# A change to a kernel

A Trainium2 kernel in raw Bass. Each change is traced through the code before it is run; then its result is given, and at the end why.

## The inputs

From the reference program:

~~~python
D_MODEL = 1024
BATCH = 1
SEQ = 512
DEPTH = 2
N_EVEN = (DEPTH + 1) // 2
N_ODD = DEPTH // 2
EPS = 1e-6
HG_HEADS = 4
HG_DIM = 128
HG_WIDTH = HG_HEADS * HG_DIM
HG_CHUNK = 64
MLA_HEADS = 4
MLA_Q_RANK = 256
MLA_KV_RANK = 128
MLA_NOPE = 128
MLA_ROPE = 64
MLA_V = 128
MLA_QK = MLA_NOPE + MLA_ROPE
MLA_WIDTH = MLA_HEADS * MLA_V
ATTN_BLOCK = 128
ROPE_BASE = 10000.0
IN_SPLITS = (HG_WIDTH, HG_WIDTH, HG_WIDTH, HG_WIDTH, MLA_Q_RANK, MLA_KV_RANK, MLA_ROPE)
IN_WIDTH = 4 * HG_WIDTH + MLA_Q_RANK + MLA_KV_RANK + MLA_ROPE
MIX_WIDTH = HG_WIDTH + MLA_WIDTH
S5_GROUP = 16
S5_GROUPS = D_MODEL // S5_GROUP
S5_STATE = 64
S5_CHUNK = 128
DT_MIN = 1e-3
DT_MAX = 1e-1
MEM_LEN = 256
XA_HEADS = 4
XA_DIM = D_MODEL // XA_HEADS
D_FF = 2816
CONV_W = 3
kernel_name = 'hybrid_hgrn2_mla_s5_memxattn_convffn'
~~~

The reference program's inputs, by name, type and shape:

~~~text
x: float32 [1, 512, 1024]
mem: float32 [1, 256, 1024]
positions: int32 [1, 512]
norm_mix: float32 [2, 1024]
norm_xa: float32 [2, 1024]
norm_mem: float32 [2, 1024]
norm_ffn: float32 [2, 1024]
xa_wq: float32 [2, 1024, 1024]
xa_wk: float32 [2, 1024, 1024]
xa_wv: float32 [2, 1024, 1024]
xa_wo: float32 [2, 1024, 1024]
xa_q_norm: float32 [2, 256]
xa_k_norm: float32 [2, 256]
ffn_w_up: float32 [2, 1024, 5632]
ffn_conv_w: float32 [2, 3, 5632]
ffn_conv_b: float32 [2, 5632]
ffn_w_down: float32 [2, 2816, 1024]
hg_lb_logits: float32 [2, 512]
mix_w_in: float32 [1, 1024, 2496]
hg_out_norm: float32 [1, 512]
mla_q_a_norm: float32 [1, 256]
mla_w_uq: float32 [1, 256, 768]
mla_kv_a_norm: float32 [1, 128]
mla_w_ukv: float32 [1, 128, 1024]
mla_qn_nope: float32 [1, 128]
mla_qn_rope: float32 [1, 64]
mla_kn_nope: float32 [1, 128]
mla_kn_rope: float32 [1, 64]
mix_w_out: float32 [1, 1024, 1024]
s5_lam_re: float32 [1, 64, 64]
s5_lam_im: float32 [1, 64, 64]
s5_log_dt: float32 [1, 64]
s5_b_re: float32 [1, 64, 64, 16]
s5_b_im: float32 [1, 64, 64, 16]
s5_c_re: float32 [1, 64, 16, 64]
s5_c_im: float32 [1, 64, 16, 64]
s5_d: float32 [1, 1024]
s5_w_glu_a: float32 [1, 1024, 1024]
s5_w_glu_b: float32 [1, 1024, 1024]
~~~

## The kernel

This version passes the check below. Parts that the changes do not touch are left out, as marked.

~~~python
from contextlib import ExitStack
import numpy as np
import concourse.bass as bass
from concourse import mybir
ALU = mybir.AluOpType
ACT = mybir.ActivationFunctionType
F32 = mybir.dt.float32
F32R = mybir.dt.float32r
I32 = mybir.dt.int32
I8 = mybir.dt.int8
AX = mybir.AxisListType.X
P = 128
D = 1024
T = 512
MEM = 256
DEPTH = 2
KT = D // P
# ... lines 18 to 25 left out
RING = 4
GRP = 512
# ... lines 28 to 35 left out
S5_L = 8
S5_N = T // S5_L
# ... lines 38 to 42 left out
def plan_chunks():
# ... lines 44 to 48 left out
    sizes += [("glu", 16), ("k1", 8), ("v1", 8), ("xq1", 8), ("xo1", 8)]
# ... lines 50 to 56 left out
CHUNK = plan_chunks()
PAR = {"mix": 0, "xa": 16, "mem": 32, "ffn": 48, "xq": 64, "xk": 68, "lb": 72, "hgo": 80, "qa": 84, "kva": 86,
# ... lines 59 to 62 left out
def build(nc, A, out, stop="end"):
    ctx = ExitStack()
    with ctx:
# ... lines 66 to 68 left out
        def sem(name):
            if name not in sems:
                sems[name] = ctx.enter_context(nc.semaphore(name))
            return sems[name]
        h = sb("h", [P, KT, T])
        xhi = sb("xhi", [P, KT, T], F32R)
        xlo = sb("xlo", [P, KT, T], F32R)
# ... lines 76 to 80 left out
        kx = sb("kx", [P, KT, MEM])
# ... lines 82 to 95 left out
        sq = sb("sq", [P, 2, T])
        std = sb("std", [P, 2, T])
        rstd = sb("rstd", [P, 2, T])
# ... lines 99 to 101 left out
        def view(at, *shape):
            n = int(np.prod(shape))
            assert at + n <= SCR
            v = scr[:, at:at + n]
            if len(shape) == 2:
                v = v.rearrange("p (a b) -> p a b", a=shape[0])
            return v
# ... lines 109 to 116 left out
        memT = view(10240, KT, MEM)
        posi = view(12800, 1, T)[:, 0].bitcast(I32)
        hgoff = sq[:].rearrange("p a b -> p (a b)").rearrange("p (h c) -> p h c", h=HEADS)
# ... lines 120 to 126 left out
        qx = view(0, KT, T)
# ... lines 128 to 135 left out
        it_x = view(7424, 1, P)[:, 0].bitcast(I32)
        it_lt = view(7552, 1, P)[:, 0].bitcast(I32)
        it_sh = view(7680, LEVELS + 1, P).bitcast(I32)
        otok = view(0, NT, D)
        mini = sb("mini", [P, 64])
        u5 = view(0, KT, T)
        wtr = view(4096, S5_TG, P)
        kbd = view(5120, S5_L, P)
        ca = view(6144, S5_TG, P)
        wst = view(7168, S5_TG, P)
        cosb = view(8192, S5_TG, S5_N)
        sinb = view(8704, S5_TG, S5_N)
        dec = view(9216, S5_TG, S5_N)
        pq1, pq2 = (view(9728 + 1024 * i, 2 * S5_L, 64).rearrange("p (v j) c -> p v j c", v=2) for i in range(2))
        (pw1, qw1), (pw2, qw2) = ((a[:, 0], a[:, 1]) for a in (pq1, pq2))
        sp5 = view(11776, 16, 64)
        lamn = view(12800, 2, P)
        pq_tmp = [view(5152 + 512 * i, 8, 64).rearrange("p (v j) c -> p v j c", v=2) for i in range(3)]
        rb = kx[:, 0:4, :].rearrange("p a b -> p (a b)").rearrange("p (j c) -> p j c", c=P)
        ub = kx[:, 4:6, :].rearrange("p a b -> p (a b)").rearrange("p (g n) -> p g n", g=S5_TG)
        u_dram = nc.dram_tensor("u_blocks", (KT, P, T), F32).ap()
        dsb, g5, t5, hs = (vx[:, i // 2, (i % 2) * T:(i % 2 + 1) * T] for i in range(4))
# ... lines 158 to 165 stand in the diff
        bmask = shc[:, 8:136]
        hswap = shc[:, 136:264]
        nrow = shc[:, 264:328]
        npos = shc[:, 328:392]
        glua = view(0, 4, T)
        glub = view(2048, 4, T)
        ps = [ctx.enter_context(nc.psum_tensor(f"acc{i}", [P, GRP], F32)) for i in range(8)]
        acc_ready = [sem(f"acc_ready{b}") for b in range(3)]
        acc_free = [sem(f"acc_free{b}") for b in range(4)]
        down_ready = [sem(f"down_ready{b}") for b in range(3)]
        down_free = [sem(f"down_free{b}") for b in range(4)]
        loaded = [sem(f"loaded{s}") for s in range(RING)]
        G = {}
        names = (["latent", "f", "q", "i", "g", "k0_0", "k0_1", "v0", "hg_out", "uq", "uqr", "kn", "vm", "mla_out",
                  "mix_out_0", "mix_out_1", "xq0_0", "xq0_1", "xa0_0", "xa0_1", "xo0_0", "xo0_1"]
                 + [f"up0_{i}" for i in range(11)] + ["glu_0", "glu_1", "glu_2", "glu_3"]
                 + ["k1_0", "k1_1", "v1"] + ["xq1_0", "xq1_1", "xa1_0", "xa1_1", "xo1_0", "xo1_1"]
                 + [f"up1_{i}" for i in range(11)])
        for n_, name in enumerate(names):
            G[name] = n_
        END, READY, n_ = {}, {}, 0
        for name in names:
            base = name.rsplit("_", 1)
            if name in CHUNK and name != "glu":
# ... lines 190 to 201 left out
        order = ["transposes", "norm0", "w_in", "kv0", "hg", "mla_proj", "mla", "mix_out", "xq0", "xa0", "xo0",
                 "ffn0", "s5", "glu", "kv1", "xq1", "xa1", "xo1", "ffn1", "end"]
# ... lines 204 to 206 left out
        units = {}
        state = {"u": 0, "t": 0}
        def plan_units(name, n, tiles, w):
            units[name] = []
            for _ in range(n):
                units[name].append((state["u"], state["t"], tiles, w))
                state["u"] += 1
                state["t"] += tiles
        for name, n, tiles, w in [("mix0", 1, 8, T), ("mem0", 1, 8, MEM), ("cq", 1, 2, T), ("ckv", 1, 1, T),
                                  ("xk0", 4, 2, MEM), ("hgo", 4, 1, T), ("qn", 4, 1, T), ("qr", 2, 1, T),
                                  ("kn", 4, 1, T), ("kr", 1, 1, T), ("xa0", 1, 8, T), ("xq0", 4, 2, T),
                                  ("ffn0", 1, 8, T), ("mix1", 1, 8, T), ("mem1", 1, 8, MEM), ("xk1", 4, 2, MEM),
                                  ("xa1", 1, 8, T), ("xq1", 4, 2, T), ("ffn1", 1, 8, T)]:
            plan_units(name, n, tiles, w)
        split_at, n_ = {}, 0
        for name in ["mix0", "mem0", "cq", "ckv", "xa0", "ffn0", "mem1", "xa1", "ffn1"]:
            split_at[name] = n_
            n_ += units[name][0][2]
        ATT = {"mla": 0, "xa0": 16, "xa1": 32}
        def pcol(name, i=0):
            c = PAR[name] + i
            return par[:, c:c + 1]
        block = ctx.enter_context(nc.Block())
        @block.sync
        def _(sp):
            def chunk(n, slot, src0, src1, width=GRP, split=None):
                if split is not None:
                    sp.wait_ge(sem("chunk_split"), split)
                for kk, src in enumerate((src0, src1)):
# ... lines 236 to 238 left out
                    sp.dma_start(dst, src).then_inc(loaded[slot], 16)
            def matrix(first, w, groups, col0=0, width=GRP):
                rows = w.rearrange("(k p) n -> k p n", p=P)
                def group(base, cols):
                    for c in range(4):
                        n = base + c
                        early = isinstance(n, int) and n < RING
                        chunk(n, (first + c) % RING, rows[2 * c][:, cols], rows[2 * c + 1][:, cols], width,
                              None if early else n - RING + 1)
                if groups == 1:
                    group(first, slice(col0, col0 + width))
                else:
                    with sp.Fori(0, groups) as g:
                        group(g * 4 + first, bass.ds(g * GRP + col0, GRP))
# ... lines 253 to 259 left out
            def mlp(layer):
                up = A["ffn_w_up"][layer].rearrange("(k p) (v f) -> k p v f", p=P, v=2)
                down = A["ffn_w_down"][layer].rearrange("(k p) n -> k p n", p=P)
                for third, (a, b) in enumerate(THIRDS):
                    first = CHUNK[f"up{layer}_{third}"]
                    with sp.Fori(0, b - a) as i:
# ... lines 266 to 276 left out
            sp.dma_start(xin, A["x"][0].rearrange("(t p) d -> p t d", p=P)).then_inc(sem("x_loaded"), 16)
            sp.dma_start(min_, A["mem"][0].rearrange("(t p) d -> p t d", p=P)).then_inc(sem("mem_loaded"), 16)
            r = 0
            for name in ["norm_mix", "norm_xa", "norm_mem", "norm_ffn", "xa_q_norm", "xa_k_norm", "hg_lb_logits",
                         "hg_out_norm", "mla_q_a_norm", "mla_kv_a_norm", "mla_qn_nope", "mla_kn_nope"]:
                rows = A[name].rearrange("a (b c) -> (a b) c", c=P)
                sp.dma_start(prow[r:r + rows.shape[0], 0, :], rows).then_inc(sem("par_loaded"), 16)
                r += rows.shape[0]
            for name in ["mla_qn_rope", "mla_kn_rope"]:
                for half in range(2):
                    sp.dma_start(prow[r:r + 1, 0, half * ROPE:(half + 1) * ROPE], A[name]).then_inc(
                        sem("par_loaded"), 16)
                r += 1
            sp.dma_start(prow[r:r + 8, 0, :], A["s5_d"].rearrange("a (b c) -> (a b) c", c=P)).then_inc(
                sem("par_loaded"), 16)
            cw = A["ffn_conv_w"].rearrange("a b (c d) -> (a b c) d", d=P)
            cb = A["ffn_conv_b"].rearrange("a (c d) -> (a c) d", d=P)
            sp.dma_start(prow[:, 1, :], cw[0:128]).then_inc(sem("par_loaded"), 16)
            sp.dma_start(prow[:, 2, :], cw[128:256]).then_inc(sem("par_loaded"), 16)
            sp.dma_start(prow[0:8, 3, :], cw[256:264]).then_inc(sem("par_loaded"), 16)
            sp.dma_start(prow[8:96, 3, :], cb).then_inc(sem("par_loaded"), 16)
            sp.dma_start(shc[:], A["shape_const"]).then_inc(sem("par_loaded"), 16)
            sp.dma_start(posi, A["positions"].partition_broadcast(P) if False else
                         A["positions"].broadcast_to([P, T])).then_inc(sem("pos_loaded"), 16)
            w_in = A["mix_w_in"][0]
            if on("w_in"):
                matrix(CHUNK["latent"], w_in, 1, 4 * GRP, 448)
                rows = w_in.rearrange("(k p) n -> k p n", p=P)
                for c in range(RING):
                    for kk in range(2):
                        sp.dma_start(wraw[:, c, kk, 448:512], rows[2 * c + kk][:, 4 * GRP + 384:4 * GRP + 448]
                                     ).then_inc(loaded[c], 16)
                matrix(CHUNK["f"], w_in, 1, GRP)
                matrix(CHUNK["q"], w_in, 1, 0)
                matrix(CHUNK["i"], w_in, 2, 2 * GRP)
            if on("kv0"):
                matrix(CHUNK["k0"], A["xa_wk"][0], 2)
                matrix_v(CHUNK["v0"], A["xa_wv"][0])
            if on("mla_proj"):
                uq = A["mla_w_uq"][0].rearrange("(k p) (h c) -> k p h c", p=P, h=HEADS)
                n = CHUNK["uq"]
                chunk(n, n % RING, uq[0][:, :, 0:P], uq[1][:, :, 0:P], GRP, n - RING + 1)
                chunk(n + 1, (n + 1) % RING, uq[0][:, :, P:P + ROPE], uq[1][:, :, P:P + ROPE], HEADS * ROPE,
                      n + 1 - RING + 1)
                ukv = A["mla_w_ukv"][0].rearrange("p (h v c) -> v p h c", h=HEADS, v=2)
                n = CHUNK["ukv"]
                chunk(n, n % RING, ukv[0], ukv[1], GRP, n - RING + 1)
            if on("mix_out"):
# ... lines 325 to 335 stand in the diff
                    c_im = A["s5_c_im"][0].rearrange("(i g) m p -> i (g m) p", g=S5_TG)
                    def s5_tile(i):
                        gs = bass.ds(i * S5_TG, S5_TG)
                        for dst, srcs in ((x1, (b_re, b_im)), (x2, (b_im, b_re))):
                            for half in range(2):
                                sp.dma_start(dst[half * 64:half * 64 + 64, :].rearrange("p (g m) -> p g m",
                                                                                       m=S5_M),
                                             srcs[half][:, gs, :]).then_inc(sem("s5_loaded"), 16)
                        for dst, srcs in ((cn1, (c_re, c_im)), (cn2, (c_im, c_re))):
                            for half in range(2):
                                src = srcs[half][bass.ds(i, 1)].rearrange("a p c -> (a p) c") if not isinstance(
                                    i, int) else srcs[half][i]
                                sp.dma_start(dst[:, half * 64:half * 64 + 64], src).then_inc(
                                    sem("s5_loaded"), 16)
                    def s5_inputs(i):
                        rows = u_dram[i] if isinstance(i, int) else u_dram[bass.ds(i, 1)].rearrange(
                            "a p t -> (a p) t")
                        for j in range(S5_L):
# ... lines 354 to 362 stand in the diff
                        s5_tile(i)
                        sp.wait_ge(sem("s5_d"), i)
                        s5_inputs(i)
                if layer and on("glu"):
                    sp.wait_ge(sem("s5_g"), KT)
# ... lines 368 to 375 stand in the diff
                    sp.dma_start(min_, A["mem"][0].rearrange("(t p) d -> p t d", p=P)).then_inc(
                        sem("mem_loaded"), 16)
                    matrix(CHUNK["k1"], A["xa_wk"][1], 2)
                    matrix_v(CHUNK["v1"], A["xa_wv"][1])
                if on(f"xq{layer}"):
                    matrix(CHUNK[f"xq{layer}"], A["xa_wq"][layer], 2)
                if on(f"xo{layer}"):
                    matrix(CHUNK[f"xo{layer}"], A["xa_wo"][layer], 2)
                if not layer and on("ffn0"):
                    for c, name in enumerate(["s5_lam_re", "s5_lam_im"]):
                        for half in range(2):
                            sp.dma_start(lamn[0:64, c, half * 64:half * 64 + 64], A[name][0]).then_inc(
                                sem("s5_par_loaded"), 16)
                    sp.dma_start(sp5[:, 2, :], A["s5_log_dt"].broadcast_to([P, 64])).then_inc(
                        sem("s5_par_loaded"), 16)
                if on(f"ffn{layer}"):
                    mlp(layer)
            if not on("mla_proj"):
                sp.wait_ge(sem("pos_loaded"), 16)
            if on("end"):
                o = out[0].rearrange("(t p) d -> p t d", p=P)
                for t in range(NT):
                    sp.wait_ge(sem("out_copied"), 2 * t + 2)
                    sp.dma_start(o[:, t], otok[:, t]).then_inc(sem("stored"), 16)
                sp.wait_ge(sem("stored"), 16 * NT)
        last = {"transposes": 0, "norm0": 0, "w_in": CHUNK["k0"], "kv0": CHUNK["uq"], "hg": CHUNK["uq"],
                "mla_proj": CHUNK["mix_out"], "mla": CHUNK["mix_out"], "mix_out": CHUNK["xq0"],
                "xq0": CHUNK["xo0"], "xa0": CHUNK["xo0"], "xo0": CHUNK["up0_0"], "ffn0": CHUNK["glu"], "s5": CHUNK["glu"],
                "glu": CHUNK["k1"]}.get(
                    stop, CHUNK["end"])
        @block.gpsimd
        def _(pool):
# ... lines 408 to 427 left out
            def split(n_base, slot, rounds, first_round):
# ... lines 429 to 435 left out
                pool.tensor_tensor(wlo[:, slot], wraw[:, slot], whi[:, slot].bitcast(F32), ALU.subtract).then_inc(
                    sem("chunk_split"), 1)
            def split_range(n0, n1):
                r0, r1 = max(-(-n0 // RING), 1), n1 // RING
                for n in range(n0, min(r0 * RING, n1)):
                    split(n, n % RING, n // RING, n < RING)
                if r1 > r0:
                    with pool.Fori(r0, r1) as r:
                        for slot in range(RING):
                            split(r * RING + slot, slot, r, False)
                for n in range(max(r0, r1) * RING, n1):
                    split(n, n % RING, n // RING, False)
            def s5_setup_pool(n, first=False):
                g8 = bass.ds(n * S5_TG, S5_TG)
                wide = [P, S5_TG, S5_L, S5_M]
                pool.wait_ge(sem("s5_c"), n * 2 + 2)
                if not first:
                    pool.wait_ge(sem("s5_ca"), n)
                for src, w, dst in ((y1, qw1, cap1), (y2, qw2, cap2)):
                    pool.tensor_tensor(
                        dst.rearrange("p g (j m) -> p g j m", m=S5_M),
                        src.rearrange("p (g m) -> p g m", m=S5_M).unsqueeze(2).broadcast_to(wide),
                        w[:, :, g8].rearrange("p j g -> p g j").unsqueeze(3).broadcast_to(wide),
                        ALU.mult).then_inc(sem("s5_cprod"), 1)
                shape = [P, S5_TG, S5_N]
                if not first:
                    pool.wait_ge(sem("s5_g"), n)
                pool.tensor_tensor(dec, sp5[:, 6, g8].unsqueeze(2).broadcast_to(shape),
                                   npos.unsqueeze(1).broadcast_to(shape), ALU.mult).then_inc(sem("s5_dec"), 1)
            def s5_ca_pool(n, first=False):
                pool.wait_ge(sem("s5_cprod"), n * 2 + 2)
                if not first:
                    pool.wait_ge(sem("s5_r"), n)
                pool.tensor_tensor(ca, cap1, cap2, ALU.add).then_inc(sem("s5_ca"), 1)
            def s5_lo_pool(i):
                pool.wait_ge(sem("s5_hi"), i + 1)
                i1 = slice(i, i + 1) if isinstance(i, int) else bass.ds(i, 1)
                pool.tensor_tensor(xlo[:, i1, :], yb[:, 1:2, :], xhi[:, i1, :].bitcast(F32),
# ... lines 474 to 481 stand in the diff
                        s5_setup_pool(i + 1)
# ... lines 483 to 490 stand in the diff
        def _(pe):
            def norm_mm(name, ones, start=None):
                for u, t0, tiles, w in units[name]:
                    if u >= 2:
                        pe.wait_ge(sem("norm_std"), u - 1)
                    for k in range(tiles):
                        pe.wait_ge(sem("norm_sq"), t0 + k + 1)
                        pe.matmul(ps[6 + u % 2][:, 0:w], ones[:], sq[:, (t0 + k) % 2, 0:w], start=(k == 0),
                                  stop=(k == tiles - 1)).then_inc(sem("norm_mm"), 1)
            def three(outp, w2, x2, start, stop):
                (ah, al), (bh, bl) = w2, x2
                pe.matmul(outp, ah, bh, start=start, stop=False, skip_group_check=True)
                pe.matmul(outp, ah, bl, start=False, stop=False, skip_group_check=True)
                return pe.matmul(outp, al, bh, start=False, stop=stop, skip_group_check=True)
            def xt(k, cols=slice(0, T)):
                return xhi[:, k, cols], xlo[:, k, cols]
            def wt(slot, kk, b, m=P):
                return whi[:, slot, kk, b * P:b * P + m], wlo[:, slot, kk, b * P:b * P + m]
            def group_1024(n0, g, act, slot0, split_wait=None, out_w=T):
                for c in range(4):
                    pe.wait_ge(sem("chunk_split"), n0 + (c + 1))
# ... lines 512 to 530 left out
            for k in range(KT):
# ... lines 532 to 539 left out
            for k in range(0, KT, 2):
# ... lines 541 to 549 left out
            if on("norm0"):
                norm_mm("mix0", ones_d)
            if on("w_in"):
                n0 = CHUNK["latent"]
                for c in range(4):
                    pe.wait_ge(sem("chunk_split"), n0 + c + 1)
# ... lines 556 to 568 left out
                for c in range(4):
                    pe.wait_ge(sem("chunk_split"), n0 + c + 1)
# ... lines 571 to 583 left out
                norm_mm("mem0", ones_d)
                norm_mm("cq", ones_256)
                norm_mm("ckv", ones_128)
# ... lines 587 to 590 left out
            def hg_level(level):
                for hd in range(HEADS):
                    if level == 0:
                        pe.wait_ge(acc_free[hd], G["q"] + 1)
                        pe.wait_ge(sem("hg_k"), hd + 1)
                        pe.wait_ge(sem("norm_rstd"), units["ckv"][0][0] + 1)
# ... lines 597 to 603 left out
            def kv(layer, fill=None):
# ... lines 605 to 612 left out
                for c in range(8):
                    s = (n0 + c) % RING
                    pe.wait_ge(sem("chunk_split"), n0 + c + 1)
# ... lines 616 to 629 left out
            if on("kv0"):
# ... lines 631 to 634 left out
                norm_mm("xk0", ones_256)
            if on("hg"):
                for hd in range(HEADS):
                    if hd == 0:
                        pe.wait_ge(sem("norm_rstd"), units["xk0"][3][0] + 1)
# ... lines 640 to 668 left out
                norm_mm("hgo", ones_128)
            if on("mla_proj"):
# ... lines 671 to 674 left out
                pe.wait_ge(sem("chunk_split"), n0 + 1)
# ... lines 676 to 680 left out
                pe.wait_ge(sem("chunk_split"), n0 + 2)
# ... lines 682 to 688 left out
                pe.wait_ge(sem("chunk_split"), n0 + 1)
# ... lines 690 to 701 left out
                norm_mm("qn", ones_128)
                norm_mm("qr", ones_64)
                norm_mm("kn", ones_128)
                norm_mm("kr", ones_64)
                for j in range(3):
                    pe.wait_ge(sem("norm_y"), (units["qr"][j] if j < 2 else units["kr"][0])[1] + 1)
# ... lines 708 to 768 left out
            def cross(layer):
                if on(f"xq{layer}"):
                    norm_mm(f"xa{layer}", ones_d)
# ... lines 772 to 775 left out
                    norm_mm(f"xq{layer}", ones_256)
                if on(f"xa{layer}"):
                    u, t0, _, _ = units[f"xq{layer}"][3]
                    pe.wait_ge(sem("norm_y"), t0 + 2)
# ... lines 780 to 801 left out
            def mlp(layer):
                norm_mm(f"ffn{layer}", ones_d)
                for third, (a, b) in enumerate(THIRDS):
# ... lines 805 to 814 left out
                    for half in range(2):
                        d = (layer * 3 + third) * 2 + half
                        for c in range(pairs):
                            n = n0 + half * pairs + c
                            pe.wait_ge(sem("chunk_split"), n + 1)
                            pe.wait_ge(sem("g_split"), layer * FT + 2 * (a + c) + 2)
                            for bk in range(4):
                                if c == 0 and d > 0:
                                    pe.wait_ge(down_free[bk], d)
                                for kk in range(2):
                                    k = 2 * c + kk
                                    m = three(ps[4 + bk][:], wt(n % RING, kk, bk), (ghi[:, k, :], glo[:, k, :]),
                                              k == 0, k == 2 * pairs - 1)
                                if bk == 3:
                                    m.then_inc(sem("chunk_used"), 1)
                                elif c == pairs - 1:
                                    m.then_inc(down_ready[bk], 1)
            cross(0)
            if on("ffn0"):
                pe.wait_ge(sem("s5_par_loaded"), 80)
                for c in range(2):
                    m = pe.transpose(ps[4][:, c * 64:c * 64 + 64], lamn[0:64, c, :], ident[0:64, 0:64])
                m.then_inc(sem("s5_lamT"), 1)
                mlp(0)
            if on("s5"):
# ... lines 840 to 847 stand in the diff
                    pe.transpose(ps[5][:, P:2 * P], cn2, ident[:]).then_inc(sem("s5_cT"), 1)
                def s5_setup_lags(n):
                    pe.wait_ge(sem("s5_w"), n + 1)
                    for tau in range(S5_L):
                        m = pe.matmul(ps[5 + tau // 4][:, (tau % 4) * P:(tau % 4 + 1) * P],
                                      wst.rearrange("p g c -> p (g c)")[:, tau::S5_L], y1,
                                      start=(tau % 4 == 0), stop=(tau % 4 == 3), skip_group_check=True)
                    m.then_inc(sem("s5_kb"), 1)
                def s5_setup_drive(n):
                    for g in range(S5_TG):
                        m = pe.transpose(ps[(7, 4)[g // 4]][:, (g % 4) * P:(g % 4 + 1) * P], wst[:, g, :], ident[:])
                    m.then_inc(sem("s5_wT"), 1)
                def s5_drive(i):
                    pe.wait_ge(sem("ub_loaded"), i * (16 * S5_L) + 16 * S5_L)
                    pe.wait_ge(sem("s5_wtc"), i * 2 + 2)
                    for g in range(S5_TG):
                        m = pe.matmul(ps[4][:, g * S5_N:(g + 1) * S5_N], wtr[:, g, :], ub[:, g, :],
                                      start=(g == 0), stop=(g == S5_TG - 1), skip_group_check=True)
                    m.then_inc(sem("s5_d"), 1)
                def s5_within(i):
                    pe.wait_ge(sem("s5_pre"), i + 1)
                    pe.wait_ge(sem("s5_kbd"), i * 2 + 2)
                    i1 = slice(i, i + 1) if isinstance(i, int) else bass.ds(i, 1)
                    for tau in range(S5_L):
                        n = (S5_L - tau) * S5_N
                        pe.matmul(ps[0][:, tau * S5_N:T], kbd[:, tau, :],
                                  u5[:, i1, 0:n].rearrange("p a b -> p (a b)"),
# ... lines 875 to 886 left out
                                      hs[:, g * S5_N:(g + 1) * S5_N], ca[:, g, :], start=(g % 4 == 0),
                                      stop=(g % 4 == 3), skip_group_check=True)
                    m.then_inc(sem("s5_r"), 1)
                def s5_back_to_features(i):
                    pe.wait_ge(sem("s5_rc"), i * 2 + 2)
                    for j in range(S5_L):
                        m = pe.matmul(ps[0][:, j * S5_N:(j + 1) * S5_N], rb[0:S5_N, j, :], ident[0:S5_N, 0:S5_N],
                                      start=False, stop=(j == S5_L - 1), skip_group_check=True)
                    m.then_inc(sem("s5_ysum"), 1)
                def s5_tile_pe(i, ahead):
                    s5_drive(i)
                    if ahead >= 1:
                        s5_setup_lags(i + 1)
                    s5_swap(i, 0)
                    s5_within(i)
                    s5_swap(i, 1)
                    if ahead >= 1:
                        s5_setup_drive(i + 1)
                    s5_across(i)
                    if ahead >= 2:
                        pe.wait_ge(sem("s5_kbd"), i * 2 + 4)
                        s5_setup_c(i + 2)
                    s5_back_to_features(i)
                s5_setup_c(0)
                s5_setup_lags(0)
                s5_setup_drive(0)
                pe.wait_ge(sem("s5_kbd"), 2)
                s5_setup_c(1)
                with pe.Fori(0, KT - 2) as i:
                    s5_tile_pe(i, 2)
                s5_tile_pe(KT - 2, 1)
                s5_tile_pe(KT - 1, 0)
            if on("glu"):
                pe.wait_ge(sem("s5_pre"), KT + 1)
                for g in range(4):
                    if g == 0:
                        pe.wait_ge(sem("s5_lo"), KT)
                    group_1024(CHUNK["glu"] + 4 * g, G[f"glu_{g}"], xt, CHUNK["glu"] % RING)
            if on("kv1"):
                pe.wait_ge(sem("mem_loaded"), 32)
                for k in range(0, KT, 2):
                    for kk in range(2):
                        for t in range(MT):
                            m = pe.transpose(ps[4 + k // 2][:, kk * MEM + t * P:kk * MEM + (t + 1) * P],
                                             min_[:, t, (k + kk) * P:(k + kk + 1) * P], ident[:])
                    m.then_inc(sem("in_T"), 1)
                pe.wait_ge(sem("in_copied"), 16)
                norm_mm("mem1", ones_d)
                kv(1)
                norm_mm("xk1", ones_256)
# ... lines 937 to 952 left out
        def _(act):
            def norm_act(name, src, split=None, first_wait=None, each_wait=None):
                us = units[name]
                def squares(j):
                    u, t0, tiles, w = us[j]
                    for k in range(tiles):
                        t = t0 + k
                        if each_wait:
                            act.wait_ge(*each_wait(j, k))
                        if t >= 2:
                            act.wait_ge(sem("norm_mm"), t - 1)
                        act.activation(sq[:, t % 2, 0:w], src(j, k), ACT.Square).then_inc(sem("norm_sq"), 1)
                if first_wait:
                    act.wait_ge(*first_wait)
                for j, (u, t0, tiles, w) in enumerate(us):
                    squares(j)
                    act.wait_ge(sem("norm_mm"), t0 + tiles)
                    if u >= 2:
                        act.wait_ge(sem("norm_rstd"), u - 1)
                    act.activation(std[:, u % 2, 0:w], ps[6 + u % 2][:, 0:w], ACT.Sqrt, bias=eps[:]).then_inc(
                        sem("norm_std"), 1)
                    if split:
                        s0 = split_at[name]
                        for k in range(tiles):
                            act.wait_ge(sem("norm_y"), t0 + k + 1)
                            act.activation(split(k), yb[:, (t0 + k) % 2, 0:w], ACT.Copy).then_inc(
# ... lines 979 to 1104 left out
            def out_hi(tiles, count):
                for j, (b, dst) in enumerate(tiles):
# ... lines 1107 to 1136 left out
            def mlp_act(layer):
                norm_act(f"ffn{layer}", lambda j, k: h[:, k, :], lambda k: xhi[:, k, :],
                         each_wait=lambda j, k: added(f"ffn{layer}", k))
                for third, (a, b) in enumerate(THIRDS):
# ... lines 1141 to 1156 left out
                    if layer == 0 and third == 1:
# ... lines 1158 to 1161 left out
                        act.activation(sp5[:, 6, :], sp5[:, 3, :], ACT.Exp, scale=float(S5_L)).then_inc(
# ... lines 1163 to 1168 left out
            if on("s5"):
                norm_act("mix1", lambda j, k: h[:, k, :], each_wait=lambda j, k: added("mix1", k))
# ... lines 1171 to 1184 left out
                def s5_output_act(i):
# ... lines 1186 to 1191 left out
                    act.wait_ge(sem("s5_pre"), i + 2)
                    act.activation(yb[:, 1, :].rearrange("p (n j) -> p j n", j=S5_L),
                                   yb[:, 0, :].rearrange("p (j n) -> p j n", j=S5_L),
# ... lines 1195 to 1198 left out
                with act.Fori(0, KT - 1) as i:
# ... lines 1200 to 1202 left out
                s5_drive_act(KT - 1)
                s5_output_act(KT - 1)
            if on("glu"):
# ... lines 1206 to 1233 left out
        def _(dve):
            def norm_dve(name, src, gain, hi=None, lo=None, first_wait=None, plain=None):
                for j, (u, t0, tiles, w) in enumerate(units[name]):
                    dve.wait_ge(sem("norm_std"), u + 1)
                    dve.reciprocal(rstd[:, u % 2, 0:w], std[:, u % 2, 0:w]).then_inc(sem("norm_rstd"), 1)
                    dve.wait_ge(sem("norm_rstd"), u + 1)
                    if first_wait:
                        for fw in first_wait:
                            dve.wait_ge(*fw)
                    for k in range(tiles):
                        t = t0 + k
                        if hi is None:
                            y = src(j, k)
                        else:
                            y = yb[:, t % 2, 0:w]
                            done = split_at[name] + k - (1 if k >= 2 else k)
                            if done:
                                dve.wait_ge(sem("x_split"), done)
                        dve.scalar_tensor_tensor(y, src(j, k), gain(j, k), rstd[:, u % 2, 0:w], ALU.mult,
                                                 ALU.mult).then_inc(sem("norm_y"), 1)
                        if hi is not None and k >= 1:
                            split_lo(name, k - 1, t - 1, w, hi, lo)
                    if hi is not None:
                        split_lo(name, tiles - 1, t0 + tiles - 1, w, hi, lo)
            def split_lo(name, k, t, w, hi, lo):
                dve.wait_ge(sem("x_hi"), split_at[name] + k + 1)
                dve.wait_ge(sem("norm_y"), t + 1)
# ... lines 1261 to 1277 stand in the diff
                step(dve.memset(hs3[:, :, 0:1], 0.0))
                dve.memset(mini[:, 33:34], 0.0).then_inc(sem("s5_pre"), 1)
                cf, sf, df = (a.rearrange("p a b -> p (a b)") for a in (cosb, sinb, dec))
                def one(i):
                    return slice(i, i + 1) if isinstance(i, int) else bass.ds(i, 1)
                def counted(at):
                    count = [0]
                    def do(ins):
                        count[0] += 1
                        ins.then_inc(sem("s5_step"), 1)
                        dve.wait_ge(sem("s5_step"), at + count[0])
                    return do, count
                def setup(n, do, first=False):
                    g8 = bass.ds(n * S5_TG, S5_TG)
                    if not first:
                        dve.wait_ge(sem("s5_wT"), n)
                        dve.wait_ge(sem("s5_cprod"), n * 2)
                    dve.wait_ge(sem("s5_cT"), n + 1)
                    dve.tensor_scalar(y1, ps[5][:, 0:P], msgn, None, ALU.mult).then_inc(sem("s5_c"), 1)
                    dve.tensor_copy(y2, ps[5][:, P:2 * P]).then_inc(sem("s5_c"), 1)
                    four = [P, S5_TG, S5_M, S5_L]
                    for x, w, dst in ((x1, pw1, wst), (x2, pw2, wtmp)):
                        do(dve.tensor_tensor(dst.rearrange("p g (m t) -> p g m t", t=S5_L),
# ... lines 1301 to 1322 left out
                    dve.wait_ge(sem("s5_trig"), n * 3 + 3)
                    do(dve.tensor_scalar(cf, half5, -2.0, 1.0, ALU.mult, ALU.add))
                    do(dve.tensor_scalar(sf, sine5, msgn, None, ALU.mult))
                def scan(i, do):
                    dve.wait_ge(sem("s5_ds"), i + 1)
                    do(dve.tensor_tensor(t5, dsb, cf, ALU.mult))
                    dve.wait_ge(sem("s5_sw"), i * 2 + 1)
                    do(dve.tensor_tensor(turn5, ps[1][:], sf, ALU.mult))
                    do(dve.tensor_tensor(t5, t5, turn5, ALU.add))
                    dve.wait_ge(sem("s5_dec"), i + 1)
                    dve.tensor_tensor_scan(g5, df, t5, 0.0, ALU.mult, ALU.add).then_inc(sem("s5_g"), 1)
                    dve.wait_ge(sem("s5_g"), i + 1)
                def back(i, do):
                    do(dve.tensor_tensor(t5, g5, cf, ALU.mult))
                    dve.wait_ge(sem("s5_sw"), i * 2 + 2)
                    do(dve.tensor_tensor(turn5, ps[1][:], sf, ALU.mult))
                    t3, s3 = (a.rearrange("p (g n) -> p g n", g=S5_TG) for a in (t5, turn5))
                    dve.tensor_tensor(hs3[:, :, 1:S5_N], t3[:, :, 0:S5_N - 1], s3[:, :, 0:S5_N - 1],
                                      ALU.subtract).then_inc(sem("s5_h"), 1)
                def output(i):
                    dve.wait_ge(sem("s5_ysum"), i + 1)
                    d = par[:, PAR["s5d"] + i:PAR["s5d"] + i + 1] if isinstance(i, int) else par[
# ... lines 1345 to 1353 stand in the diff
                setup(1, do)
                angles(1, do)
                base = steps[0] + count[0]
                def tile_dve(i, ahead, do):
                    scan(i, do)
                    back(i, do)
                    if ahead >= 1:
                        setup_lags(i + 1)
                        setup_end(i + 1, do)
                    if ahead >= 2:
                        setup(i + 2, do)
                    output(i)
                    if ahead >= 2:
                        angles(i + 2, do)
                with dve.Fori(0, KT - 2) as i:
                    do, count = counted(i * S5_TILE_STEPS + base)
                    tile_dve(i, 2, do)
                    assert count[0] == S5_TILE_STEPS, count
                do, count = counted(base + (KT - 2) * S5_TILE_STEPS)
                tile_dve(KT - 2, 1, do)
                tile_dve(KT - 1, 0, do)
            steps = [0]
# ... lines 1376 to 1389 left out
            def s5_params_dve():
# ... lines 1391 to 1398 left out
                step(dve.tensor_scalar(v(9), v(9), float(S5_L), None, ALU.mult))
# ... lines 1400 to 1406 left out
                step(dve.reciprocal(v(9), v(13)))
# ... lines 1408 to 1419 left out
                while m < S5_L:
# ... lines 1421 to 1444 left out
            if on("norm0"):
                dve.wait_ge(sem("par_ready"), 2)
                norm_dve("mix0", lambda j, k: h[:, k, :], lambda j, k: pcol("mix", k),
                         lambda k: xhi[:, k, :], lambda k: xlo[:, k, :])
            if on("w_in"):
# ... lines 1450 to 1457 left out
                dve.reciprocal(lb[:, 4, :], lb[:, 5, :]).then_inc(sem("lb_ready"), 1)
# ... lines 1459 to 1472 left out
                norm_dve("mem0", lambda j, k: memT[:, k, :], lambda j, k: pcol("mem", k),
                         lambda k: ghi[:, k // 2, (k % 2) * MEM:(k % 2 + 1) * MEM],
                         lambda k: glo[:, k // 2, (k % 2) * MEM:(k % 2 + 1) * MEM])
                norm_dve("cq", lambda j, k: lat[:, k, :], lambda j, k: pcol("qa", k), lambda k: ghi[:, 4 + k, :],
                         lambda k: glo[:, 4 + k, :])
                norm_dve("ckv", lambda j, k: lat[:, 2, :], lambda j, k: pcol("kva"), lambda k: ghi[:, 6, :],
# ... lines 1479 to 1508 left out
            if on("kv0"):
                norm_dve("xk0", lambda j, k: kx[:, 2 * j + k, :], lambda j, k: pcol("xk", k))
            if on("hg"):
# ... lines 1512 to 1514 left out
                norm_dve("hgo", lambda j, k: hgq[:, j, :], lambda j, k: pcol("hgo", j))
                for hd in range(HEADS):
                    dve.wait_ge(sem("norm_y"), units["hgo"][hd][1] + 1)
# ... lines 1518 to 1524 left out
            if on("mla_proj"):
# ... lines 1526 to 1544 left out
                norm_dve("qn", lambda j, k: qn[:, j, :], lambda j, k: pcol("qn"))
                norm_dve("qr", lambda j, k: qr[:, j, :], lambda j, k: pcol("qr"))
                norm_dve("kn", lambda j, k: kn[:, j, :], lambda j, k: pcol("kn"))
                norm_dve("kr", lambda j, k: kpe[:, 0, :], lambda j, k: pcol("kr"))
# ... lines 1549 to 1561 left out
            def attention_dve(name, keys, scale, after=None):
                a0 = ATT[name]
                def normalize(i):
# ... lines 1565 to 1567 left out
                    dve.reciprocal(mini[:, 24 + u % 2:25 + u % 2], mini[:, 16 + u % 2:17 + u % 2]).then_inc(
# ... lines 1569 to 1585 left out
            def out_lo(tiles, hi0):
                for j, (b, dst) in enumerate(tiles):
# ... lines 1588 to 1606 left out
            def cross_dve(layer):
                if on(f"xq{layer}"):
                    norm_dve(f"xa{layer}", lambda j, k: h[:, k, :], lambda j, k: pcol("xa", 8 * layer + k),
                             lambda k: xhi[:, k, :], lambda k: xlo[:, k, :])
                    norm_dve(f"xq{layer}", lambda j, k: qx[:, 2 * j + k, :],
                             lambda j, k: pcol("xq", 2 * layer + k))
# ... lines 1613 to 1620 left out
            def mlp_dve(layer):
                norm_dve(f"ffn{layer}", lambda j, k: h[:, k, :], lambda j, k: pcol("ffn", 8 * layer + k),
# ... lines 1623 to 1676 left out
            if on("ffn0"):
                dve.wait_ge(sem("s5_lamT"), 1)
# ... lines 1679 to 1682 left out
            if on("glu"):
# ... lines 1684 to 1692 left out
            if on("kv1"):
                norm_dve("mem1", lambda j, k: memT[:, k, :], lambda j, k: pcol("mem", 8 + k),
                         lambda k: ghi[:, k // 2, (k % 2) * MEM:(k % 2 + 1) * MEM],
                         lambda k: glo[:, k // 2, (k % 2) * MEM:(k % 2 + 1) * MEM])
                norm_dve("xk1", lambda j, k: kx[:, 2 * j + k, :], lambda j, k: pcol("xk", 2 + k))
# ... lines 1698 to 1701 left out
_INS = ["x", "mem", "positions", "norm_mix", "norm_xa", "norm_mem", "norm_ffn", "xa_wq", "xa_wk", "xa_wv", "xa_wo",
# ... lines 1703 to 1705 left out
        "s5_c_re", "s5_c_im", "s5_d", "s5_w_glu_a", "s5_w_glu_b"]
# ... lines 1707 to 1718 left out
def kernel(**inputs):
# ... lines 1720 to 1724 left out
    A = {name: nc.dram_tensor(name, a.shape, mybir.dt.from_np(a.dtype), kind="ExternalInput").ap()
         for name, a in arrays.items()}
    out = nc.dram_tensor("out", (1, T, D), F32, kind="ExternalOutput").ap()
    build(nc, A, out)
    result = run_bass_kernel_spmd(nc, [arrays], core_ids=[0])
    return result.results[0]["out"]
~~~

## The check

Each version is built for the chip and then run in the instruction-level simulator with its race detector on. The run must end, and the outputs must be finite and agree with the reference within bounds. A version can fail by a data race, a semaphore race, a deadlock, NaN or inf, wrong values, a read of memory that it has not written, or a refusal by the build. The simulator fills memory that was never written with NaN and refuses most reads of bytes that still belong to an earlier tile. The race detector takes semaphore waits and drains, with what follows from them, as order. Queue order serves between TensorE's matmuls and transposes, except in the row-tile case below; on another engine it does not order a compute instruction's write after an earlier compute instruction's read, whatever the distance. It also counts as data races, when nothing orders them, two engines on one PSUM bank and 32-partition quadrant, reads included; two matmuls from different row tiles of one tiling mode into one bank and quadrant; and two Pool instructions in which different Q7 cores both read or both write the same 16 partitions, the cores being counted from each operand's start partition. A wait on an engine's compute instruction covers its earlier compute instructions. Most reads of SBUF or PSUM bytes last written under another tensor's name are refused, padding included.

## Change 1, to the kernel above

~~~diff
--- before.py
+++ after.py
@@ -158,8 +158,7 @@
         wtmp, cap1, cap2 = (wraw[:, i].rearrange("p a b -> p (a b)").rearrange("p (j c) -> p j c", c=P)
                             for i in range(3))
         sine5 = wraw[:, 3, 0, :]
-        x1, x2 = sq[:, 0, 0:P], sq[:, 0, P:2 * P]
-        cn1, cn2 = sq[:, 1, 0:P], sq[:, 1, P:2 * P]
+        x1, x2, cn1, cn2 = (view(12800 + P * i, 1, P)[:, 0] for i in range(4))
         y1, y2 = sq[:, 0, 2 * P:3 * P], sq[:, 0, 3 * P:4 * P]
         ang5, turn5, half5, round5 = rstd[:, 0], rstd[:, 1], std[:, 0], std[:, 1]
         sgn = shc[:, 2:3]
@@ -325,11 +324,6 @@
                 matrix(CHUNK["mix_out"], A["mix_w_out"][0], 2)
             for layer in range(DEPTH):
                 if layer and on("s5"):
-                    matrix(CHUNK["glu"], A["s5_w_glu_a"][0], 1)
-                    for k in range(KT):
-                        sp.wait_ge(sem("norm_y"), units["mix1"][0][1] + k + 1)
-                        sp.dma_start(u_dram[k], u5[:, k, :]).then_inc(sem("u_stored"), 16)
-                    sp.wait_ge(sem("norm_mm"), units["mix1"][0][1] + 8)
                     b_re = A["s5_b_re"][0].rearrange("g p m -> p g m")
                     b_im = A["s5_b_im"][0].rearrange("g p m -> p g m")
                     c_re = A["s5_c_re"][0].rearrange("(i g) m p -> i (g m) p", g=S5_TG)
@@ -354,9 +348,17 @@
                             sp.dma_start(ub[S5_L - 1 - j::S5_L],
                                          rows[:, j * S5_N:(j + 1) * S5_N].rearrange(
                                              "(g m) n -> m g n", m=S5_M)).then_inc(sem("ub_loaded"), 16)
+                    def s5_store(k):
+                        sp.wait_ge(sem("norm_y"), units["mix1"][0][1] + k + 1)
+                        sp.dma_start(u_dram[k], u5[:, k, :]).then_inc(sem("u_stored"), 16)
+                    sp.wait_ge(sem("s5_lamT"), 1)
                     s5_tile(0)
+                    s5_store(0)
+                    sp.wait_ge(sem("u_stored"), 16)
+                    s5_inputs(0)
+                    for k in range(1, KT):
+                        s5_store(k)
                     sp.wait_ge(sem("u_stored"), 16 * KT)
-                    s5_inputs(0)
                     with sp.Fori(1, KT) as i:
                         sp.wait_ge(sem("s5_cT"), i)
                         sp.wait_ge(sem("s5_w"), i)
@@ -368,8 +370,6 @@
                     sp.wait_ge(sem("s5_ca"), KT)
                     for g in range(2):
                         for j, name in enumerate(["s5_w_glu_a", "s5_w_glu_b"]):
-                            if g == 0 and j == 0:
-                                continue
                             matrix(CHUNK["glu"] + 8 * g + 4 * j, A[name][0], 1, g * GRP)
                 if layer and on("kv1"):
                     sp.wait_ge(sem("s5_ysum"), KT)
@@ -474,8 +474,8 @@
                                    ALU.subtract).then_inc(sem("s5_lo"), 1)
             if last:
                 if on("s5"):
-                    split_range(0, CHUNK["glu"] + RING)
-                    pool.wait_ge(sem("chunk_split"), CHUNK["glu"] + RING)
+                    split_range(0, CHUNK["glu"])
+                    pool.wait_ge(sem("chunk_split"), CHUNK["glu"])
                     s5_setup_pool(0, first=True)
                     s5_ca_pool(0, first=True)
                     with pool.Fori(0, KT - 1) as i:
@@ -483,8 +483,8 @@
                         s5_lo_pool(i)
                         s5_ca_pool(i + 1)
                     s5_lo_pool(KT - 1)
-                    if last > CHUNK["glu"] + RING:
-                        split_range(CHUNK["glu"] + RING, last)
+                    if last > CHUNK["glu"]:
+                        split_range(CHUNK["glu"], last)
                 else:
                     split_range(0, last)
         @block.tensor
@@ -840,8 +840,6 @@
                 for b in (2, 3):
                     pe.wait_ge(down_free[b], 6)
                 norm_mm("mix1", ones_d)
-                pe.wait_ge(sem("norm_std"), units["mix1"][0][0] + 1)
-                pe.wait_ge(sem("s5_pre"), 1)
                 def s5_setup_c(n):
                     pe.wait_ge(sem("s5_loaded"), n * 128 + 128)
                     pe.transpose(ps[5][:, 0:P], cn1, ident[:])
@@ -1261,17 +1259,6 @@
                 dve.tensor_tensor(lo(k), yb[:, t % 2, 0:w], hi(k).bitcast(F32), ALU.subtract).then_inc(
                     sem("x_split"), 1)
             def s5_dve():
-                u, t0, tiles, w = units["mix1"][0]
-                dve.wait_ge(sem("norm_std"), u + 1)
-                dve.reciprocal(rstd[:, u % 2, :], std[:, u % 2, :]).then_inc(sem("norm_rstd"), 1)
-                dve.wait_ge(sem("norm_rstd"), u + 1)
-                for k in range(KT):
-                    def blocked(a):
-                        return a.rearrange("p (n j) -> p j n", j=S5_L)
-                    dve.scalar_tensor_tensor(u5[:, k, :].rearrange("p (j n) -> p j n", j=S5_L),
-                                             blocked(h[:, k, :]), pcol("mix", 8 + k),
-                                             blocked(rstd[:, u % 2, :]), ALU.mult, ALU.mult).then_inc(
-                                                 sem("norm_y"), 1)
                 step(dve.tensor_scalar(mini[:, 32:33], sgn, -1.0, None, ALU.mult))
                 msgn = mini[:, 32:33]
                 hs3 = hs.rearrange("p (g n) -> p g n", g=S5_TG)
@@ -1345,9 +1332,21 @@
                         :, bass.ds(i + PAR["s5d"], 1)]
                     dve.scalar_tensor_tensor(yb[:, 0:1, :], u5[:, one(i), :], d, ps[0][:].unsqueeze(1), ALU.mult,
                                              ALU.add).then_inc(sem("s5_pre"), 1)
-                dve.wait_ge(sem("chunk_split"), CHUNK["glu"] + RING)
+                dve.wait_ge(sem("chunk_split"), CHUNK["glu"])
                 do, count = counted(steps[0])
                 setup(0, do, first=True)
+                u, t0, tiles, w = units["mix1"][0]
+                dve.wait_ge(sem("norm_std"), u + 1)
+                dve.reciprocal(rstd[:, u % 2, :], std[:, u % 2, :]).then_inc(sem("norm_rstd"), 1)
+                dve.wait_ge(sem("norm_rstd"), u + 1)
+                for k in range(KT):
+                    def blocked(a):
+                        return a.rearrange("p (n j) -> p j n", j=S5_L)
+                    dve.scalar_tensor_tensor(u5[:, k, :].rearrange("p (j n) -> p j n", j=S5_L),
+                                             blocked(h[:, k, :]), pcol("mix", 8 + k),
+                                             blocked(rstd[:, u % 2, :]), ALU.mult, ALU.mult).then_inc(
+                                                 sem("norm_y"), 1)
+                dve.wait_ge(sem("norm_y"), t0 + tiles)
                 angles(0, do)
                 setup_lags(0)
                 setup_end(0, do)
~~~

### Trace

1. Hunks in order.
 - Names: `x1, x2, cn1, cn2` move from `sq` to scratch columns 12800 to 13311. `y1, y2` stay in `sq[:, 0, 256:512]`.
 - SP start: the early glu matrix load, the stores and the `norm_mm` wait leave the head of the S5 block.
 - SP stores: `s5_store` is added. The order becomes `s5_lamT` wait, `s5_tile(0)`, store 0, inputs 0, stores 1 to 7, and a wait for 128.
 - SP glu: the `continue` goes, so all four glu matrices load late.
 - Pool: both splits now turn at `CHUNK["glu"]`.
 - PE: after `norm_mm("mix1", ones_d)`, the waits on `norm_std` and on `s5_pre` >= 1 go.
 - DVE: the mix1 normalisation moves from the top of `s5_dve` to between `setup(0)` and `angles(0)`. A `norm_y` wait is added, and the `chunk_split` wait falls by RING.

2. Unit numbers. Units before mix1: 1+1+1+1+4+4+4+2+4+1+1+4+1 = 29, so u = 29 and u % 2 = 1. Tiles before it: 8+8+2+1+8+4+4+2+4+1+8+8+8 = 66, so t0 = 66. The mix1 sum therefore lands in `ps[7]`, and std and rstd use half 1.

3. Are the new operand bytes free? The view ends at 13312, the same end as `posi`, whose assert passes. Columns 12800 to 13055 were `lamn`, read by the two PE transposes, the last of which increments `s5_lamT`. SP waits `s5_lamT` >= 1 before `s5_tile(0)`, and a wait on that transpose covers the earlier one. `sp5` ends at 11776 + 1024 = 12800, so it does not overlap. Columns 13056 to 13311 held positions. The lines that read them, and some other scratch views, are left out. No printed view clashes.

4. Can `y1` be written while PE still reads `sq`? DVE `setup(0)` runs `dve.wait_ge(sem("s5_cT"), n + 1)` with n = 0. PE increments `s5_cT` on the second transpose of `s5_setup_c(0)`, after all eight mix1 matmuls in its program order. Those matmuls are the last readers of the old `sq` contents, and each waited for the ACT square that wrote its half. The write of `y1` is ordered.

5. Does the first tile load reach its count? `s5_tile(0)` makes four x loads and four c loads, 8 * 16 = 128, and PE waits `n * 128 + 128` = 128. For tile 1, SP first waits `s5_cT` >= 1 and `s5_w` >= 1, which cover the readers of cn and of x respectively. Where `s5_w` is incremented is in left-out lines.

6. Is there a cycle between SP, PE and DVE? SP issues tile 0 with only `s5_lamT` needed, which PE gives before `mlp(0)`. PE transposes, DVE finishes `setup(0)`, then normalises and increments `norm_y` from 67 to 74. SP `s5_store(0)` waits 67, stores, waits `u_stored` 16, and loads ub. At that point only one store is in flight, so 16 means store 0 is complete. Stores 1 to 7 bring 128, which SP awaits before the loop. No cycle appears.

7. Does DVE normalisation clash with setup? It writes `rstd[:, 1]` and reads `std[:, 1]`; `turn5` and `round5` are those bytes. The added wait for `norm_y` 74 precedes `angles(0)`, so the reads finish before later writes. `u5` is columns 0 to 4095, while `wst` begins at 7168. The step counter does not move inside the normalisation, so `counted` stays aligned.

8. Does late glu loading hit S5 temporaries in `wraw`? SP waits `s5_g` >= 8 and `s5_ca` >= 8 before loading. `scan(7)` follows `setup(7)` and `setup_end(7)` on DVE, so `wtmp` and `sine5` are finished; `s5_ca` 8 covers cap1 and cap2. Pool splits `CHUNK["glu"]` onward after its S5 loop, and the group base and slots agree.

9. What did the removed PE waits protect? First, banks 4 to 7 from the FFN down results. The mix1 squares wait `added("mix1", k)` for all eight h tiles, and PE waits `norm_sq` 74, so by the printed shape those drains are ordered ahead of `s5_setup_c(0)`.

10. The second thing is the mix1 sum in `ps[7]`. ACT reads it: `act.activation(std[:, u % 2, 0:w], ps[6 + u % 2][:, 0:w], ACT.Sqrt, ...)`, and increments `norm_std` to 30. The old PE line waited `norm_std` >= 30 before any S5 bank write. Which PE instruction next touches bank 7? `s5_setup_c(0)` uses `ps[5]`. `s5_setup_lags(0)` uses `ps[5 + tau // 4]`, banks 5 and 6. `s5_setup_drive(0)` uses `ps[(7, 4)[g // 4]]`, so g = 0 to 3 transpose into `ps[7]`.

11. What orders those transposes behind the ACT read? Between `norm_mm("mix1")` and drive, PE waits only `s5_loaded` 128 and `s5_w` >= 1. `norm_mm` itself waited `norm_std` >= u - 1 = 28, an earlier unit. `s5_loaded` comes from SP, which waited only `s5_lamT`. `s5_w` comes from DVE when the drive weights are ready. In the printed body, `setup(0)` waits `chunk_split` and `s5_cT`, then copies y1, y2 and multiplies into `wst` and `wtmp`, all before DVE reaches its moved `norm_std` >= 30 wait.

12. Could `s5_w` come after that wait? Its increment is in left-out lines. It announces `wst`, built from x1, x2, pw1 and pw2 inside `setup`, and `angles` deals with cos and sin, so `setup` is its likely place. In that case no path runs from ACT's Sqrt to PE's transposes. If it stood in `angles`, the wait chain would close, but nothing printed indicates that.

13. Is it a fault by the machine's rules? The Trainium skill's PSUM page says a TensorE write and a ScalarE read of one bank and quadrant at once collide, and nothing arbitrates. The Sqrt reads all 512 columns over 128 partitions, so bytes overlap too. ACT probably finishes first, since DVE has much work in between, but timing is not order; values would likely stay right.

14. Weighing: the remaining hunks close on printed waits, apart from hidden scratch users. The first expected report is an unordered pair on `ps[7]`: ACT's mix1 Sqrt read against the transposes of `s5_setup_drive(0)`. The forecast is a data race, resting on `s5_w` being raised within `setup(0)`.

Verdict before the run: it fails with a data race (chance of passing: 12 in 100).

### Result

The version failed with a data race.

~~~text
PsumBankConflict: PSUM bank conflict (core 0): PE WRITE(acc7) and the earlier Activation READ(acc7) both use PSUM bank 7, partitions 0-31, and nothing orders them: the earlier instruction is Activation instruction #397 and engine PE is only synchronized with Activation instructions through #396.
Prior Instruction I-8895 : ACT Activation wait:S[norm_rstd]>=28 out=[dt.float32@std_set+512:[[1024, 128], [1, 512]]] in=[dt.float32@acc7_set:[[512, 128], [1, 512]], dt.float32@eps_set:[[1, 128], [1, 1]], 1, 0] func=ActivationFunctionType.Sqrt  update:S[norm_std]++1
Current Instruction I-5156 :  PE Matmult out=[dt.float32@acc7_set:[[512, 128], [1, 128]]] in=[dt.float32@ident_set:[[128, 128], [1, 128]], dt.float32@scr_set+7168:[[13312, 128], [1, 128]]] start_tensor_calc=True stop_tensor_calc=True is_transpose=True tile_size=(128, 128) tile_position=(0, 0) 
~~~

## Trying a fix

Steps 10 and 11 found this. Activation #397 is the mix1 Sqrt, reading `acc7` behind `norm_rstd` >= 28. I-5156 is the g = 0 transpose from `wst` at scratch column 7168. PE needs `norm_std` >= 30 before bank 7; waiting beside `s5_setup_drive(0)` leaves earlier setup free.

~~~diff
--- before.py
+++ after.py
@@ -908,4 +908,5 @@
                 s5_setup_c(0)
                 s5_setup_lags(0)
+                pe.wait_ge(sem("norm_std"), units["mix1"][0][0] + 1)
                 s5_setup_drive(0)
                 pe.wait_ge(sem("s5_kbd"), 2)
~~~

The wait for `norm_std` >= 30 orders all bank 7 transposes after the Sqrt. No cycle arises: that Sqrt needs only `norm_mm` 74 and `norm_rstd` 28, and neither depends on the drive setup. Banks 5 and 6 have earlier readers covered through `norm_sq` 74. The remaining risk is a second fault behind this one, chiefly a left-out user of scratch columns 12800 to 13311 or a left-out wait relying on the old normalisation order. Chance of passing: 82 in 100.

The patched version passed the check.

The pass confirms that the wait orders the Sqrt before the transposes and brings no deadlock; the patched version was not run on a chip. It cures the fault and gives up only the unordered overlap of that read with the drive. The wait could also stand right after `norm_mm("mix1", ones_d)`, where the change removed it, but would then hold back `s5_setup_c(0)` and the lags too. The scratch users that the forecast feared stand in left-out lines; the check reported no fault there. The cover of banks 5 and 6 through `norm_sq` 74 rests on `added`, whose body is also left out; the check reported no conflict on those banks.

## Why change 1 failed

The rule that decides is the check's: two engines on one PSUM bank and 32-partition quadrant need an order between them. Before the change, PE's own wait on `norm_std` supplied it, and so did its wait on `s5_pre`, because DVE then normalised before raising that semaphore. The Trainium skill's PSUM page says that a TensorE write and a ScalarE read there at once raise `PSUM_COLLISION` and that the read mostly gets wrong data, so a chip is exposed too, though no run showed whether they overlap in time.

The trace in hindsight. Steps 10 and 11 decided it, and they hold. The recount gives 29 units and 66 tiles before mix1, `norm_std` 30 after its Sqrt, and `norm_y` 67 to 74. Step 12 guessed where `s5_w` is raised, since the line is left out. The first run settles that doubt: no path through `s5_w` covers the Sqrt. Step 3 left hidden scratch users open, and step 5 left the readers behind `s5_w` open. The patched version keeps both arrangements, so the check found nothing there. Step 13's expectation that values would likely stay right was not tested.

To carry over. When a change removes or moves a wait at a phase boundary, list every PSUM bank and quadrant that the next phase reads or writes, and find, for each, what orders those accesses after the earlier reads and writes by every other engine.
